# A change to a kernel

A Trainium2 kernel in Tile. Each change is traced through the code before it is run; then its result is given, and at the end why.

## The inputs

From the reference program:

~~~python
D_MODEL = 2048
BATCH = 1
SEQ = 512
DEPTH = 1
DEC_BATCH = 8
DEC_SEQ = 1
PAST_LEN = 256
PAGE_SIZE = 128
M_HEADS = 4
M_DK = 128
M_DV = 256
F_HEADS = 8
F_DH = 128
D_FF = 5632
CONV_W = 3
CHUNK = 128
Q_BLOCK = 128
NORM_EPS = 1e-6
M_QK = M_HEADS * M_DK
M_V = M_HEADS * M_DV
F_W = F_HEADS * F_DH
SPLIT_SIZES = (M_QK, M_QK, M_V, M_V, M_HEADS, M_HEADS, F_W, F_W, F_W, F_HEADS, D_MODEL, D_MODEL)
SPLIT_POINTS = tuple(sum(SPLIT_SIZES[:i + 1]) for i in range(len(SPLIT_SIZES) - 1))
P_IN = sum(SPLIT_SIZES)
IDX_M_FORGET = 5
IDX_F_FORGET = 9
kernel_name = 'hybrid_mlstm_fox_convffn_adaln_step'
~~~

The reference program's inputs, by name, type and shape:

~~~text
x_prompt: float32 [1, 512, 2048]
x_sample: float32 [8, 1, 2048]
c_prompt: float32 [1, 2048]
c_sample: float32 [8, 2048]
cache_k: float32 [1, 20, 128, 8, 128]
cache_v: float32 [1, 20, 128, 8, 128]
cache_logf: float32 [1, 20, 128, 8]
page_table: int32 [8, 2]
state_C: float32 [1, 8, 4, 256, 128]
state_n: float32 [1, 8, 4, 128]
state_m: float32 [1, 8, 4]
state_conv: float32 [1, 8, 2, 5632]
w_ada: float32 [1, 2048, 12288]
b_ada: float32 [1, 12288]
norm1_w: float32 [1, 2048]
w_in: float32 [1, 2048, 10256]
b_in: float32 [1, 10256]
m_hnorm_w: float32 [1, 1024]
f_qnorm_w: float32 [1, 128]
f_knorm_w: float32 [1, 128]
w_proj_a: float32 [1, 1024, 2048]
w_proj_b: float32 [1, 1024, 2048]
w_out: float32 [1, 2048, 2048]
norm2_w: float32 [1, 2048]
w_ffn_in: float32 [1, 2048, 11264]
conv_w: float32 [1, 3, 5632]
conv_b: float32 [1, 5632]
w_ffn_out: float32 [1, 5632, 2048]
~~~

## The kernel

This version passes the check below. Parts that the changes do not touch are left out, as marked.

~~~python
from contextlib import ExitStack
import numpy as np
import concourse.bass as bass
import concourse.tile as tile
from concourse import mybir
from concourse._compat import with_exitstack
from concourse.masks import make_identity
F32 = mybir.dt.float32
F32R = mybir.dt.float32r
BF16 = mybir.dt.bfloat16
I32 = mybir.dt.int32
AF = mybir.ActivationFunctionType
ALU = mybir.AluOpType
AX = mybir.AxisListType
P = 128
DM = 2048
KC = DM // P
SEQ = 512
NS = 8
N = SEQ + NS
HN = N // 2
# ... lines 22 to 34 left out
C_ADA = 0
# ... lines 36 to 51 left out
def tile_hybrid_step(ctx: ExitStack, tc: tile.TileContext, I, O):
    nc = tc.nc
    S, V, G, T = nc.scalar, nc.vector, nc.gpsimd, nc.tensor
    cp = ctx.enter_context(tc.tile_pool(name="cp", bufs=1))
    cm = tc.alloc_tile_pool(name="cm", bufs=1, side="right")
    wp = ctx.enter_context(tc.tile_pool(name="wp", bufs=2))
    hp = ctx.enter_context(tc.tile_pool(name="hp", bufs=2 * KC))
    sp = ctx.enter_context(tc.tile_pool(name="sp", bufs=33))
    tp = ctx.enter_context(tc.tile_pool(name="tp", bufs=4))
    pa = ctx.enter_context(tc.tile_pool(name="pa", bufs=2, space=bass.MemoryType.PSUM))
    pm = ctx.enter_context(tc.tile_pool(name="pm", bufs=4, space=bass.MemoryType.PSUM))
# ... lines 63 to 73 left out
    def pt(name, dt=F32):
        return sp.tile([P, 528], dt, tag="p", name=nm(name), bufs=8)
    def tiny(name):
        return tp.tile([P, 32], F32, tag="tiny", name=nm(name), bufs=12)
    def mm_ps(name):
        return pm.tile([P, 512], F32, tag="mm", name=nm(name))
    def acc_ps(name):
        return pa.tile([P, 2, 512], F32, tag="acc", name=nm(name))
    def dram(shape, name):
        return dp.tile(shape, F32, tag=nm(name), name=nm(name))
    def log_exp():
# ... lines 85 to 89 left out
    cs = const([P, KC, 32], "cs")
# ... lines 91 to 106 left out
    G.affine_select(mask_m, mask_m, pattern=[[1, P]], compare_op=ALU.is_ge, fill=NEG,
                    base=0, channel_multiplier=-1)
    mask_f = mconst([P, P], "mask_f", BF16)
    G.memset(mask_f, 0.0)
    G.affine_select(mask_f, mask_f, pattern=[[-1, P]], compare_op=ALU.is_ge, fill=NEG,
                    base=0, channel_multiplier=1)
# ... lines 113 to 125 left out
        return wp.tile([P, 1024], F32, tag="raw", name=nm("raw"), bufs=8)
    def wraw(src):
        raw = raw_tile()
        with tc.high_priority():
            nc.sync.dma_start(raw[:, :src.shape[1]], src)
        return raw
# ... lines 132 to 135 left out
        wh, wl = ((more[0] if more and turn[0] % 3 == 0 else wp).tile([P, 1024], F32R, tag=t, name=nm(t))
                  for t in ("wh", "wl"))
# ... lines 138 to 143 left out
    def wsplit(src, raw=None):
        with tc.high_priority():
            return wtwo([raw or wraw(src)], src.shape[1])
    def on(f, *a):
        return lambda: f(*a)
# ... lines 149 to 162 left out
    def dense(src, xs, name, raw=None):
        acc = acc_ps(name)
# ... lines 165 to 183 left out
            hi = hp.tile([P, 528], F32R, tag="hl", name=nm(name + "h"))
            lo = hp.tile([P, 528], F32R, tag="hl", name=nm(name + "l"))
# ... lines 186 to 196 left out
    class Pair:
# ... lines 198 to 218 left out
        def split(self, n):
            src = {1: (0, 0), 2: (0, 1), 4: (1, 1), 5: 1, 6: 2, 3: 4, 7: 3}[n]
            whole = None if isinstance(src, int) or self.early == 1 else self.s[src]
# ... lines 222 to 261 left out
    def run_pairs(units, early, late, start=None):
        loads = {2: {1: ((0, 0),), 2: ((1, 0), (1, 1)), 5: ((0, 1),)},
                 1: {1: ((0, 0),), 3: ((1, 0), (1, 1)), 5: ((0, 1),)}}[early]
        for t in range(-early if start is None else start, 7 * len(units) + 5):
            u, r = divmod(t, 7)
            now, nxt = (units[v] if 0 <= v < len(units) else None for v in (u, u + 1))
            if 0 <= u - 1 < len(units):
                units[u - 1].after(r + 7)
            if now:
                if r > 0:
                    now.take(now.order[r - 1])
                now.ahead(r)
            if nxt:
                if r in loads and now:
                    nxt.load(*loads[r])
                if r >= 7 - early:
                    nxt.ahead(r - 7)
            if t in late:
                late[t]()
            if now:
                now.product(now.order[r])
# ... lines 283 to 286 left out
        for ps, a, b in parts:
# ... lines 288 to 310 left out
        ps = [mm_ps("ms") for _ in range(2)]
# ... lines 312 to 322 left out
        ps = mm_ps(name)
        T.matmul(ps, sel[:, i:i + 1].to_broadcast([P, P]), rows[:, :SEQ], start=True, stop=True)
        return ps
    ada = const([P, 96, 9], "ada")
    def ada_mm(ps, steps, pinned):
        for g, (k, w, first, last) in enumerate(steps):
            ins = T.matmul(ps[32 * g:32 * g + 32, :], cs[:, k, :], w, start=first, stop=last, tile_position=(0, 32 * g))
            if pinned and g == 0:
                tc.keep_in_program_order(ins)
    def ada_out(ps, n):
        sb = cm.tile([P, 512], F32, tag="ads", name=nm("ads"))
        tc.keep_in_program_order(S.copy(sb[:, :n * P], ps[:, :n * P]))
        return sb
    def ada_turn(sb, n):
        p2 = mm_ps("adq")
        for j in range(n):
            T.transpose(p2[:, j * P:(j + 1) * P], sb[:, j * P:(j + 1) * P], ident)
        return p2[:, :n * P].rearrange("p (j g i) -> p j g i", j=n, g=4)
    def wide(c, n):
        return sv[:, c:c + n].unsqueeze(2).to_broadcast([P, n, 9])
    def ada_add_one(c0, n, ncol):
        dst = ada[:, c0:c0 + n, :]
        V.tensor_scalar(dst, dst, 1.0, None, op0=ALU.add)
        V.tensor_tensor(dst, dst, wide(ncol, n), op=ALU.mult)
    class First:
# ... lines 348 to 352 left out
        def load(self, end=KC):
            while self.todo:
# ... lines 355 to 363 left out
                for which in (SC1, SH1):
                    raw = (hp, sp)[tag == "s"].tile([P, 528], F32, tag=tag, name=nm("ar"))
# ... lines 366 to 370 left out
        def part(self, c0, n, s):
            w = n * P
            if s == 0:
                self.ps = mm_ps("adp")
# ... lines 375 to 382 left out
        def finish(self, c0, n):
            t = ada_turn(ada_out(self.ps, n), n)
            for i, which in enumerate((SC1, SH1)):
                d0 = which * 16 + c0
                dst = ada[:, d0:d0 + n, :]
# ... lines 388 to 395 left out
    def ada_steps(which):
        box = []
        col0 = which * DM
        def part(k):
            if k == 0:
                box.append(mm_ps("adp"))
            raw = [[wraw(I["w_ada"][i * P:(i + 1) * P, col0 + e * 1024:col0 + (e + 1) * 1024]) for e in range(2)]
# ... lines 403 to 408 left out
        def last():
            t = ada_turn(box[1], 4)
            c0 = which * 16
            dst = ada[:, c0:c0 + 16, :].rearrange("p (g j) i -> p j g i", g=4)
            bias = wide(C_ADA + c0, 16).rearrange("p (g j) i -> p j g i", g=4)
# ... lines 414 to 418 left out
    SH1, SC1, G1, SH2, SC2, G2 = range(6)
# ... lines 420 to 425 left out
    def scaled(dst, src, c, sc, halves=(0, 1)):
        a = sc * 16 + c
        c0, c1 = halves[0] * HN, min(SEQ, halves[-1] * HN + HN)
# ... lines 429 to 437 left out
    def load_group():
        if groups:
            c0, j0, m = groups.pop(0)
            raw = raw_tile()
# ... lines 442 to 444 left out
    for _ in range(4):
# ... lines 446 to 466 left out
    for i, (c0, n) in enumerate(phases):
# ... lines 468 to 471 left out
        for j in range(NPRE):
# ... lines 473 to 479 left out
            acc = acc_ps("pre")
# ... lines 481 to 486 left out
            acc = acc[:, :, :HN]
# ... lines 488 to 508 left out
    tc.keep_in_program_order(G.iota(io, pattern=[[0, 1]], base=0, channel_multiplier=1))
# ... lines 510 to 513 left out
    V.tensor_scalar(ptf, ptf, float(P), iof, op0=ALU.mult, op1=ALU.add)
# ... lines 515 to 519 left out
        V.tensor_scalar(t, ptf, 2.0, float(e), op0=ALU.mult, op1=ALU.add)
# ... lines 521 to 524 left out
        return G.indirect_dma_start(dst, None, src, bass.IndirectOffsetOnAxis(ap=idx, axis=0))
# ... lines 526 to 529 left out
    acc, gt, _ = w_in("gates")
    S.activation(z2(gt), acc, AF.Identity, bias=col(C_BG))
# ... lines 532 to 562 left out
        ps = mm_ps("ltp")
# ... lines 564 to 580 left out
        mm, m = cm[cur][:MH, :SEQ], cm[1 - cur][:MH, :SEQ]
# ... lines 582 to 585 left out
        S.activation(m, m, AF.Exp, scale=-1.0)
# ... lines 587 to 591 left out
        ps = mm_ps("aTp")
# ... lines 593 to 597 left out
        V.tensor_tensor(msr, igs, lfm, op=ALU.subtract)
        V.tensor_tensor(msr, msr, m0, op=ALU.max)
        V.tensor_tensor(msr, msr, lfm, op=ALU.add)
# ... lines 601 to 607 left out
        ps = mm_ps("scb")
# ... lines 609 to 617 left out
    def m_proj(kind):
        acc, t, n = w_in("m" + kind)
# ... lines 620 to 648 left out
        ps = mm_ps("ST")
# ... lines 650 to 661 left out
        ps = mm_ps("qkt")
# ... lines 663 to 687 left out
    def m_values(H, jj):
        ps = mm_ps("vtp")
# ... lines 690 to 696 left out
        S.copy(v3[:, :, :256], ps.rearrange("p (j c) -> p j c", j=2))
# ... lines 698 to 701 left out
        else:
            H.vr.append(halves_r(ps[:, :256], 256, 2))
    def m_states(H):
# ... lines 705 to 710 left out
        for bg_ in range(2):
            b0 = bg_ * 4
            qk_b = []
            for w in range(2):
                t = pt("qkb")
                nc.sync.dma_start(t[:, :512].rearrange("p (b d) -> p b d", b=4),
                                  dq[hh, b0:b0 + 4, w].partition_broadcast(P))
                qk_b.append(t[:, :512].rearrange("p (b d) -> p b d", b=4))
            for e in range(2):
                c0 = pt("c0")
                c3 = c0[:, :512].rearrange("p (b d) -> p b d", b=4)
                nc.sync.dma_start(c3, I["state_C"][hh, e, :, b0:b0 + 4, :])
                tmp = pt("tmp")
# ... lines 724 to 731 left out
    def m_den(H):
        psd = mm_ps("den")
        for j in range(NB - 1):
            for i, d in enumerate(H.dts[j]):
# ... lines 736 to 742 left out
        V.tensor_tensor(rd, rd, pse, op=ALU.max)
        V.reciprocal(rd, rd)
    def m_num(H, e):
        psn = mm_ps("num")
# ... lines 747 to 752 left out
        H.hm.append(t)
        if e == 1:
            H.dts = H.rd = H.vr = None
    def m_keys(H):
        ps = mm_ps("ktp")
# ... lines 758 to 762 left out
    def m_state(H):
        ps = mm_ps("Cp")
# ... lines 765 to 767 left out
        S.copy(cpo[:, :257], ps[:, :257])
        G.dma_start(O["Cp"][H.i], cpo[:, :257])
        H.kt = H.vt = None
    def m_tokens(H):
# ... lines 772 to 779 left out
        sq = [pt("sq") for _ in range(2)]
# ... lines 781 to 784 left out
    def m_out(H):
        r = rsqrt(sums_r(H.sq), 1.0 / 256)
        for e in range(2):
# ... lines 788 to 791 left out
            ya.append(split(sp, "s", t, "ya"))
        if H.i == MH - 1:
            G.dma_start(O["ns"], nso)
    def three(ps, w, x, first, last):
        for i, (a, b) in enumerate(((w[0], x[0]), (w[0], x[1]), (w[1], x[0]))):
            T.matmul(ps, a, b, start=(first and i == 0), stop=(last and i == 2))
    for hh in range(MH):
# ... lines 799 to 802 left out
        bg += [None, on(m_decay, H), on(m_rows, H), None, None, None]
        bg += [on(m_scores, H, j) for j in range(NB)] + [on(m_dots, H)]
        H.v = [m_proj("v"), m_proj("v")]
        bg += [None, on(m_values, H, 0), on(m_values, H, 1), on(m_states, H), None, on(m_den, H), None, on(m_bound, H),
               on(m_keys, H), None, None, None, on(m_num, H, 0), None, on(m_num, H, 1), None, on(m_state, H)]
        H.o = [m_proj("o"), m_proj("o")]
        bg += [None] * 12 + [on(m_tokens, H)] + [None] * 6 + [on(m_out, H)]
    dmg = dram([KC, P, N], "dmg")
    def w_gate(j, which):
        i = 1 + 24 + 24 + which * KC + j
        acc = dense(I["w_in"][i], h, "gate")
        sg = st("sgm")
        S.activation(z2(sg), acc, AF.Sigmoid, bias=col(C_BIN + i - 1))
# ... lines 816 to 819 left out
    while bg:
        sgs.append(w_gate(len(sgs), 0))
# ... lines 822 to 827 left out
    def h_sums(i):
        u = [pt("hu") for _ in range(2)]
        for t, c in zip(u, (i, 8 + i)):
            V.tensor_tensor(t[:, :N], h[c][0][:, :N].bitcast(F32), h[c][1][:, :N].bitcast(F32), op=ALU.add)
        b11, b12, b21, b22 = (t[:, o:o + HN] for t in u for o in (0, HN))
        V.tensor_tensor(b11, b11, b12, op=ALU.subtract)
        V.tensor_tensor(b12, b22, b12, op=ALU.subtract)
        V.scalar_tensor_tensor(b22, b22, -1.0, b11, op0=ALU.mult, op1=ALU.subtract)
        V.scalar_tensor_tensor(b21, b22, -1.0, b21, op0=ALU.mult, op1=ALU.subtract)
        for n, f in ((5, b11), (6, b22), (7, b12), (4, b21)):
            t = st("hf", F32R) if n in (5, 6) else pt("hf", F32R)
            hX[n][i] = hi, lo = parts_of(t)
            S.copy(hi, f)
# ... lines 841 to 846 left out
    class GatePair(Pair):
        def __init__(self, gates, order):
            self.gates = gates
            super().__init__([I["w_in"][49 + g] for g in gates], hX, order, 1)
        def temp(self, name):
            return pt(name)
# ... lines 853 to 858 left out
        def out(self, e):
            g = self.gates[e]
            parts = (self.tt[:, :HN], self.tg[:, :HN]) if e == 0 else (self.tg[:, HN:N], self.tt[:, HN:N])
            for z, t in enumerate(parts):
# ... lines 863 to 865 left out
                G.dma_start((dmg[g] if g < KC else dsg[g - KC])[:, o], t)
        def after(self, r):
# ... lines 868 to 870 left out
            if r == 7:
                S.activation(self.tg[:, HN:N], self.x, AF.Sigmoid, bias=b[1], scale=-1.0)
                self.pa = []
                for g in self.gates:
                    self.pa.append(pt("pao") if g < KC else None)
                    if g < KC:
                        nc.sync.dma_start(self.pa[-1][:, :N], dmg[g])
            if r == 8:
                S.activation(self.tt[:, HN:N], self.tt[:, HN:N], AF.Sigmoid, bias=b[1], scale=-1.0)
                S.activation(self.tt[:, :HN], self.tt[:, :HN], AF.Sigmoid, bias=b[0])
                S.activation(self.tg[:, :HN], self.tg[:, :HN], AF.Sigmoid, bias=b[0])
# ... lines 882 to 887 left out
    class ValuePair(GatePair):
        def __init__(self, heads):
            self.heads = heads
            self.chunks = [25 + 3 * hh + 2 for hh in heads]
            Pair.__init__(self, [I["w_in"][i] for i in self.chunks], hX, ORDER, 1)
        def out(self, e):
            hh = self.heads[e]
            parts = (self.tt[:, :HN], self.tg[:, :HN]) if e == 0 else (self.tg[:, HN:N], self.tt[:, HN:N])
            for z, t in enumerate(parts):
# ... lines 897 to 899 left out
        def after(self, r):
# ... lines 901 to 903 left out
            if r == 7:
                S.activation(self.tg[:, HN:N], self.x, AF.Identity, bias=b[1], scale=-1.0)
            if r == 8:
                S.activation(self.tt[:, HN:N], self.tt[:, HN:N], AF.Identity, bias=b[1], scale=-1.0)
                S.activation(self.tt[:, :HN], self.tt[:, :HN], AF.Identity, bias=b[0])
                S.activation(self.tg[:, :HN], self.tg[:, :HN], AF.Identity, bias=b[0])
# ... lines 910 to 915 left out
    units = [GatePair(gates[2 * i:2 * i + 2], ORDER if i else ORDER1) for i in range(len(gates) // 2)]
    units[2:2] = [ValuePair((2 * i, 2 * i + 1)) for i in range(FH // 2)]
    early = {}
    for j in range(KC):
        if j == KC - 3:
            early = {c: wraw(I["w_pa"][c]) for c in range(j, KC)}
        if j == KC - 2:
            units[0].load((0, 0), (1, 0))
        if j == KC - 1:
            units[0].load((1, 1), (0, 1))
        acc = dense(I["w_pa"][j], ya, "pa", raw=early.pop(j, None))
        if j == KC - 1:
            with tc.high_priority():
                units[0].split(1)
                units[0].total(1)
                units[0].total(2)
        if j < NG:
            t = sgs[j]
            V.tensor_tensor(z2(t), acc, z2(t), op=ALU.mult)
        else:
            t = pt("pao")
            S.copy(z2(t), acc)
        G.dma_start(dmg[j], t[:, :N])
# ... lines 939 to 944 left out
    T, V, S = (Ordered(tc, e) for e in (T, V, S))
# ... lines 946 to 950 left out
    run_pairs(units, 1, {}, 0)
    hX = units = t = None
    T, V, S = nc.tensor, nc.vector, nc.scalar
# ... lines 954 to 961 left out
    psb = mm_ps("sbias")
# ... lines 963 to 980 left out
    def f_norm(t, nw, out):
        parts = sums_r(out.sq)
        r, u = st("rr"), pt("rt")
        for ps, a, b in parts:
            S.activation(r[:, a:b], ps, AF.Ln, scale=1.0 / DK, bias=eps)
        S.activation(r[:, :N], r[:, :N], AF.Exp, scale=-0.5)
        S.activation(u[:, :N], r[:, :N], AF.Square, scale=(0.5 / DK) ** 0.5)
        for ps, a, b in parts:
# ... lines 989 to 996 left out
    def f_norm_q(H):
        if H.i == 0:
            log_exp()
# ... lines 1000 to 1002 left out
    def f_square(H, t):
        sq = pt("sq")
        S.activation(sq[:, :N], t[:, :N], AF.Square)
        H.sq = parts_r(sq, V)
    def f_values(H):
        ps = mm_ps("vtp")
# ... lines 1009 to 1012 left out
        S.copy(H.last[:, :P], ps[:, 3 * P:])
    def f_forget(H):
        psb = spread(R["nF"], H.i, "nFb")
        H.nf = st("nfb")
        S.copy(H.nf[:, :SEQ], psb)
    def f_scores(H, i):
        n = (i + 1) * P
        ps = mm_ps("fS")
# ... lines 1021 to 1029 left out
        S.activation(s[:, :n], s[:, :n], AF.Exp, bias=sm[:, 0:1], accum_out=sm[:, 1:2])
        V.reciprocal(sm[:, 1:2], sm[:, 1:2])
        V.tensor_scalar(s[:, :n], s[:, :n], sm[:, 1:2], None, op0=ALU.mult)
        H.p.append(s)
        if i == NB - 1:
            H.q = H.k = H.v = H.qr = H.kr = H.nf = None
    def f_turn(H, j):
        w = SEQ - j * P
        ps = mm_ps("fPT")
# ... lines 1039 to 1041 left out
        H.pt[j] = split(sp, "s", ps, "fp", w)
        if j == 1:
            S.copy(H.last[:, P:2 * P], ps[:, w:w + P])
    def f_attend(H, j):
        if j == 0:
            H.y = mm_ps("fy")
        o = slice(j * P, (j + 1) * P)
        if j < NB - 1:
            three(H.y[:, j * P:], [t[:, o] for t in H.vt], [t[:, :SEQ - j * P] for t in H.pt.pop(j)], j == 0, False)
# ... lines 1051 to 1053 left out
        yf.append(st("yf"))
        S.copy(yf[-1][:, :SEQ], H.y)
        H.vt = H.last = H.y = None
    def f_proj(H, i):
        wi[0] = 25 + 3 * H.i + i
        acc, t, n = w_in("fi")
        S.activation(z2(t), acc, AF.Identity, bias=col(C_BIN + n - 1))
# ... lines 1061 to 1067 left out
    def s_rows(e):
        ps = mm_ps("qSt")
        T.transpose(ps[:32, :P], qS[:, e].rearrange("p b h -> p (b h)"), ident)
        qrow = pt("qrow")
        V.tensor_copy(qrow[:32, :P], ps[:32, :P])
        nc.sync.dma_start(dqf[e].rearrange("b (h d) -> (b h) d", h=4), qrow[:32, :P])
    def s_load(i):
        e, b = divmod(i, NS)
        qb = pt("qb")
        nc.sync.dma_start(qb[:, :512], dqf[e, b].partition_broadcast(P))
        kps = [pt("kp") for _ in range(NPG)]
        W.k[i] = qb, kps
        for g, kp in enumerate(kps):
            gather(kp[:, :512], I["cache_k"], idx_h[e][:, b * NPG + g:b * NPG + g + 1])
    def s_scores(i):
        e, b = divmod(i, NS)
        qb, kps = W.k.pop(i)
        v = Ordered(tc, nc.vector)
        for g, kp in enumerate(kps):
# ... lines 1087 to 1090 left out
        V.tensor_tensor(sc, sc, sbias, op=ALU.add)
    def s_softmax():
        pqk = pt("pqk")[:, :64]
        V.tensor_tensor(pqk.rearrange("p (b e h) -> p e b h", b=NS, e=2), qS, kS, op=ALU.mult)
        ps = mm_ps("sS")
# ... lines 1096 to 1101 left out
        S.activation(pp[:64, :257], ps[:64, :257], AF.Exp, bias=sm[:64, 0:1], accum_out=sm[:64, 1:2])
        V.reciprocal(sm[:64, 1:2], sm[:64, 1:2])
        V.tensor_scalar(pp[:64, :257], pp[:64, :257], sm[:64, 1:2], None, op0=ALU.mult)
    def s_weights():
        ps = mm_ps("sPT")
# ... lines 1107 to 1116 left out
    def s_gather(i):
        e, g, b = i // 8 % 2, i // 4 % 2, i // 16 * 4 + i % 4
        W.v[i] = (pt if i // 4 % 2 else st)("vp")
        gather(W.v[i][:, :512], I["cache_v"], idx_h[e][:, b * NPG + g:b * NPG + g + 1])
    def s_attend(n):
        g = n % 2
        if g == 0:
            W.o = mm_ps("sO")
        for b4 in range(4):
            T.matmul(W.o[32 * b4:32 * b4 + 32, :], W.pz[:, g, n // 4 * 4 + b4, :], W.v.pop(n * 4 + b4)[:, :512],
                     start=(g == 0), stop=(g == NPG - 1), tile_position=(0, 32 * b4))
        if g == 1:
            W.ob = pt("ob")
            S.copy(W.ob[:, :512], W.o)
    def s_heads(i):
        bg4, e = divmod(i, 2)
        ob = W.ob
        ps = mm_ps("sOT")
# ... lines 1135 to 1142 left out
    def at(chunk, k, f, *a):
        plan.setdefault(chunk * KC + k, []).append(on(f, *a))
    heads = []
    for hh in range(FH):
        H = Head()
        H.i, H.p, H.pt = hh, [], {}
        heads.append(H)
# ... lines 1150 to 1162 left out
    for e, c in enumerate((7, 15)):
# ... lines 1164 to 1192 left out
    bg += [on(run, plan[i]) if i in plan else None for i in range(max(plan) + 1)]
# ... lines 1194 to 1201 left out
    mg = [None] * KC
    calls[:] = 0, 0, 1
    def fetch_gate(j):
        mg[j] = st("sgm")
        nc.sync.dma_start(mg[j][:, :N], dsg[j])
    for j in range(NB2, KC):
        if j == NB2 + 3:
            calls[:] = 0, 1, 5
        mg[j] = w_gate(j, 1)
# ... lines 1211 to 1214 left out
    for hh in range(FH):
        hi, lo = yf[hh]
        S.copy(hi[:, SEQ:N], yS[:, :, hh])
        V.tensor_tensor(lo[:, SEQ:N], yS[:, :, hh], hi[:, SEQ:N].bitcast(F32), op=ALU.subtract)
    h = None
    mX = {n: [None] * 8 for n in range(1, 8)}
    def hl_parts(pool, tag, src, n=N):
        hi, lo = (pool.tile([P, 528], F32R, tag=tag, name=nm("mf")) for _ in range(2))
        S.copy(hi[:, :n], src[:, :n])
        V.tensor_tensor(lo[:, :n], src[:, :n], hi[:, :n].bitcast(F32), op=ALU.subtract)
        return [(hi[:, o:o + HN], lo[:, o:o + HN]) for o in (0, HN)]
    def m_first(i):
        a = mg[i]
# ... lines 1228 to 1236 stand in the diff
        V.scalar_tensor_tensor(b22, b22, -1.0, b11, op0=ALU.mult, op1=ALU.subtract)
        V.scalar_tensor_tensor(b21, b22, -1.0, b21, op0=ALU.mult, op1=ALU.subtract)
        mX[5][i], mX[7][i] = hl_parts(hp, "hl", a)
        for n, f in ((6, b22), (4, b21)):
            t = (st if i == 7 else pt)("mf", F32R)
            hi, lo = mX[n][i] = parts_of(t)
            S.copy(hi, f)
            V.tensor_tensor(lo, f, hi.bitcast(F32), op=ALU.subtract)
            if i < 7:
                G.dma_start(dxf[i + 8 * (n == 4)][:, :N], t[:, :N])
        mg[i] = mg[8 + i] = None
    dx2, dxa = dram([KC, P, N], "dx2"), dram([KC, P, N], "dxa")
    neg = {}
    class AddPair(Pair):
        def fetch(self, src):
            self.x2 = []
            for e in range(2):
                self.x2.append(self.x2_tile())
                nc.sync.dma_start(self.x2[e][:, :N], src(self.c + e))
        def add(self, e, z, t):
            x2, a = self.x2[e], self.which * 16 + self.c + e
            c0, c1 = z * HN, min(SEQ, z * HN + HN)
            V.scalar_tensor_tensor(x2[:, c0:c1], t[:, :c1 - c0],
                                   neg[self.which][:, self.c + e:self.c + e + 1] if e else ada[:, a, 0:1],
                                   x2[:, c0:c1], op0=ALU.mult, op1=ALU.add)
            if z:
                g = tiny("gs")
                V.tensor_tensor(g[:, :NS], t[:, SEQ - HN:HN], ada[:, a, 1:9], op=ALU.mult)
# ... lines 1265 to 1277 left out
    def negative(which):
        neg[which] = tiny("ng")
        V.tensor_scalar(neg[which][:, :KC], ada[:, which * 16:which * 16 + KC, 0], -1.0, None, op0=ALU.mult)
    def scale2(u, t, c):
        a = SC2 * 16 + c
        S.activation(u[:, :SEQ], t[:, :SEQ], AF.Identity, scale=ada[:, a, 0:1])
        V.tensor_tensor(u[:, SEQ:N], t[:, SEQ:N], ada[:, a, 1:9], op=ALU.mult)
    tot = []
    class WoPair(AddPair):
        which = G1
        def __init__(self, c):
            super().__init__([I["w_out"][c + e] for e in range(2)], mX, ORDER if c else ORDER1, 2)
# ... lines 1290 to 1292 left out
        def ahead(self, r):
            super().ahead(r)
            if r == 0:
                self.fetch(lambda c: I["xT"][:, c, :])
        def done(self, e):
# ... lines 1298 to 1301 left out
            if tot:
                sq = pt("sq")
                S.activation(sq[:, :N], x2[:, :N], AF.Square)
                G.dma_start(tot[0][:, :N], sq[:, :N], accum_op=ALU.add)
            else:
                tot.append(st("tot"))
                S.activation(tot[0][:, :N], x2[:, :N], AF.Square)
            u = pt("u")
# ... lines 1310 to 1316 left out
                return
            if r == 7:
                self.add(1, 0, self.x)
                self.done(0)
            if r == 8:
                self.done(1)
                self.__dict__.clear()
        def end(self, step):
            if step == 0:
                self.add(1, 0, self.x)
            if step == 1:
                super().c11()
                self.done(0)
                self.done(1)
    units = [WoPair(c) for c in range(0, KC, 2)]
    order = [j for i in range(8) for j in (i, 8 + i)]
    early = {}
    for n, j in enumerate(order):
        if n == KC - 3:
            early = {c: wraw(I["w_pb"][c]) for c in order[n:]}
        if n == KC - 2:
            assert not pending
            flush()
            b0 = SH2 * 16
            V.tensor_tensor(ada[:, b0:b0 + 16, 1:9], ada[:, b0:b0 + 16, 1:9],
                            ada[:, b0:b0 + 16, 0:1].to_broadcast([P, 16, NS]), op=ALU.subtract)
            dsh = tiny("dsh")
            V.tensor_tensor(dsh[:, :8], ada[:, b0 + 8:b0 + 16, 0], ada[:, b0:b0 + 8, 0], op=ALU.subtract)
            negative(G1)
            cm.release()
            cf = tc.alloc_tile_pool(name="cf", bufs=1, side="right")
            units[0].load((0, 0), (0, 1))
        if n == KC - 1:
# ... lines 1350 to 1357 stand in the diff
            turn[0] = 0
            with tc.high_priority():
                units[0].split(1)
                units[0].total(1)
                units[0].total(2)
# ... lines 1363 to 1373 stand in the diff
    def products(out, parts, k0, n, xs, zs, last):
        wh, wl = parts
        for k in range(k0, k0 + n):
            xh, xl = xs[k]
            o = slice((k - k0) * P, (k - k0 + 1) * P)
            for i, (a, b) in enumerate(((wh, xh), (wh, xl), (wl, xh))):
                for z in zs:
                    T.matmul(out[z], a[:, o], b[:, z * HN:(z + 1) * HN], start=(k == 0 and i == 0),
                             stop=(k == last and i == 2))
    raws = {}
    def load2(u, o, e):
        raws[u, o, e] = wraw(I["w_fi"][u + o * KF][:, e * 1024:(e + 1) * 1024])
    def parts2(u, o, e):
        return wtwo([raws.pop((u, o, e))], 1024)
    T, V, S = (Ordered(tc, e) for e in (T, V, S))
    xa, ws = [None] * KC, []
    W2 = units[-1]
    for n in (6, 4):
        for i in range(7):
            t = st("mf", F32R)
            G.dma_start(t[:, :N], dxf[i + 8 * (n == 4)][:, :N])
            mX[n][i] = parts_of(t)
    def fetch_xa(cs):
        for c in cs:
            xa[c] = st("xa")
            nc.sync.dma_start(xa[c][:, :N], dxa[c])
    def half_squares(z):
        a, b = z * HN, (z + 1) * HN
        if z:
            W2.sq = [pt("sq") for _ in range(2)]
        for e in range(2):
            S.activation(W2.sq[e][:, a:b], W2.x2[e][:, a:b], AF.Square)
    def half_norm(z):
        a, b = z * HN, (z + 1) * HN
        ps = mm_ps("ms")[:, :HN]
        for i, (w, t) in enumerate(((onesr, W2.tot[0]), (onesr, W2.tot[1]), (ones, W2.sq[0]), (ones, W2.sq[1]))):
            T.matmul(ps, w, t[:, a:b], start=(i == 0), stop=(i == 3))
        rsqrt([(ps, a, b)], 1.0 / DM, r2)
    def tot_parts():
        W2.tot = parts_r(tot.pop(), V)
# ... lines 1414 to 1422 stand in the diff
    def form():
        n = n_form[0]
        n_form[0] += 1
        in_hp = n % 2 or n < 8 if n < 32 else n < 32 + 20
        return hp.tile([P, 528], F32R, tag="hl", name=nm("bf")) if in_hp else st("bf", F32R)
    stc = cf.tile([P, KF, 2, NS], F32, tag="stc", name="stc")
    nc.sync.dma_start(stc, I["state_conv"])
    cvp = cf.tile([P, KF, 2], F32, tag="cvp", name="cvp")
    dff = dram([KF, P, N], "dff")
    def conv_start(f, at):
        c = st("cc")
        S.activation(c[:, :N], at[:, 2:2 + N], AF.Identity, scale=col(C_CW + 2 * KF + f), bias=col(C_CB + f))
# ... lines 1435 to 1445 left out
    def new_at():
        at = st("at")
        G.memset(at[:, 0:2], 0.0)
        return at
    X = {n: [None] * 8 for n in range(1, 8)}
    hb = {}
    def features(e, z, between={}):
        c0, c2 = z * HN, (z + 1) * HN
        first = (e, z) == (0, 1)
        for j in range(8 + 2):
            i = e * 8 + j
            if j < 8:
                u = xa[i]
                V.tensor_tensor(u[:, c0:c2], u[:, c0:c2], r2[:, c0:c2], op=ALU.mult)
                if z:
                    (V if i == 0 else G).tensor_tensor(u[:, SEQ:N], u[:, SEQ:N], ada[:, b0 + i, 1:9], op=ALU.add)
                hb[i, z] = form()
                S.activation(parts_of(hb[i, z])[0], u[:, c0:c2], AF.Identity, bias=shift(i))
# ... lines 1464 to 1468 left out
    acc = [[[t[:, z, :HN] for z in range(2)] for t in (acc_ps("fa"), acc_ps("fg"))]]
    def beside(some, e, z, ks=range(8)):
        for k in ks:
            for u, o, w in some:
                n = len([1 for x in done if x == (u, o, z)])
                done.append((u, o, z))
                three_of(acc[u][o][z], w, k * P, parts_of(hb[e * 8 + k, z]), n == 0, n == KC - 1)
    def eight(u, o, e, zs, w):
        for z in zs:
# ... lines 1478 to 1488 stand in the diff
        c = part.pop(f)
        S.activation(c[:, :N], c[:, :N], AF.Gelu_apprx_tanh)
        for z in range(2):
            o = slice(z * HN, (z + 1) * HN)
            V.tensor_tensor(c[:, o], acc[f][1][z], c[:, o], op=ALU.mult)
        acc[f] = None
        G.dma_start(dff[f], c[:, :N])
    def sums_of(i):
        a, b = xa[i], xa[8 + i]
        b11, b12, b21, b22 = a[:, :HN], a[:, HN:N], b[:, :HN], b[:, HN:N]
        V.tensor_tensor(b11, b11, b12, op=ALU.subtract)
# ... lines 1500 to 1502 left out
    def sum_parts(n):
        src = [{5: xa[i][:, :HN], 7: xa[i][:, HN:N], 4: xa[8 + i][:, :HN], 6: xa[8 + i][:, HN:N]}[n] for i in range(8)]
        for j in range(8 + 1):
            if j < 8:
                X[n][j] = parts_of(form())
                hi = X[n][j][0]
                if n == 6:
                    S.mul(hi, src[j], -1.0)
                else:
                    S.copy(hi, src[j])
            if j >= 1:
                hi, lo = X[n][j - 1]
                if n == 6:
                    V.scalar_tensor_tensor(lo, src[j - 1], -1.0, hi.bitcast(F32), op0=ALU.mult, op1=ALU.subtract)
                else:
                    V.tensor_tensor(lo, src[j - 1], hi.bitcast(F32), op=ALU.subtract)
# ... lines 1519 to 1524 stand in the diff
    beside(some, 0, 1, range(4, 8))
# ... lines 1526 to 1536 stand in the diff
    for e in range(2):
        xa[KC - 2 + e] = st("xa")
        scale2(xa[KC - 2 + e], W2.x2[e], KC - 2 + e)
# ... lines 1540 to 1549 stand in the diff
        X[1][i], X[2][i], X[3][i] = (parts_of(hb[q]) for q in ((i, 0), (8 + i, 0), (8 + i, 1)))
    r2 = None
    sums_of(0)
    whole_conv(0)
    w0 = parts2(2, 0, 0)
    load2(1, 1, 1)
    eight(1, 0, 1, (0, 1), w)
# ... lines 1557 to 1567 stand in the diff
    w = parts2(1, 1, 1)
    load2(2, 1, 1)
# ... lines 1570 to 1579 stand in the diff
    whole_gate(1)
    sum_parts(6)
    w0 = None
    class FfnPair(Pair):
        def __init__(self, f, order):
            super().__init__((I["w_fi"][f], I["w_fi"][KF + f]), X, order, 2)
            self.f = f
        def c11(self):
            V.tensor_tensor(self.at[:, 2:2 + HN], self.z, self.tt[:, :HN], op=ALU.add)
        def c12(self):
            self.at = new_at()
# ... lines 1591 to 1605 left out
    class Whole:
        def __init__(self, f0):
            self.f0, self.fs, self.raw, self.w, self.acc = f0, [], {}, {}, {}
        def features(self, i):
            t = pt("fr")
            nc.sync.dma_start(t[:, :N], dff[self.f0 + i])
            self.raw["f", i] = t
        def split_features(self, i):
            t = self.raw.pop(("f", i))
            hi, lo = (hp.tile([P, 528], F32R, tag="hl", name=nm("fe")) if i < 2 else st("fe", F32R) for _ in range(2))
            S.copy(hi[:, :N], t[:, :N])
            V.tensor_tensor(lo[:, :N], t[:, :N], hi[:, :N].bitcast(F32), op=ALU.subtract)
            self.fs.append((hi, lo))
        def load(self, c):
            if c < KC:
                self.raw[c] = wraw(I["w_fo"][c][:, self.f0 * P:(self.f0 + NR) * P])
        def split(self, c):
            if c < KC:
                self.w[c] = wtwo([self.raw.pop(c)], NR * P)
        def products(self, c):
            out = self.acc[c] = [mm_ps("fo")[:, :HN] for _ in range(2)]
            products(out, self.w.pop(c), 0, NR, self.fs, (0, 1), NR - 1)
            if c == KC - 1:
                self.fs = None
        def out(self, c):
            t = pt("fo")
            acc = self.acc.pop(c)
            for z in range(2):
                S.activation(t[:, z * HN:(z + 1) * HN], acc[z], AF.Identity, scale=ada[:, G2 * 16 + c, 0:1])
            V.tensor_tensor(t[:, SEQ:N], acc[1][:, SEQ - HN:], ada[:, G2 * 16 + c, 1:9], op=ALU.mult)
            G.dma_start(dx2[c], t[:, :N], accum_op=ALU.add)
        def turn(self, c):
# ... lines 1638 to 1641 left out
            for _ in range(2 if c % 3 == 1 else 1):
                if self.forms:
                    self.forms.pop(0)()
            self.products(c)
        def begin(self, t):
            def a():
                for c in range(3):
                    self.load(c)
                for i in range(2):
                    self.features(i)
            def b(i):
                def f():
                    self.split_features(i)
                    self.split_features(i + 1)
                    for j in (i + 2, i + 3):
                        if j < NR:
                            self.features(j)
                    if i + 2 == NR:
                        self.forms.pop(0)()
                        self.split(0)
                        self.split(1)
                return f
            return {t - 5: a, t - 3: b(0), t - 2: b(2), t - 1: b(4), **{t + c: on(self.turn, c) for c in range(5)}}
    def forms_of(f0):
        fX = {n: [None] * 8 for n in range(1, 8)}
        raw, b4 = {}, []
        def load(i):
            if i < 8:
                raw[i] = [pt("fr") for _ in range(2)]
                for t, f in zip(raw[i], (f0 + i, f0 + 8 + i)):
                    nc.sync.dma_start(t[:, :N], dff[f])
        def hl(n, i):
            return st("ff", F32R) if n == 5 or n == 6 and i % 2 else hp.tile([P, 528], F32R, tag="hl", name=nm("ff"))
        def low(hi, lo, src):
            V.tensor_tensor(lo, src, hi.bitcast(F32), op=ALU.subtract)
        def one(i):
            if i < 8:
                a, b = raw[i]
                fX[1][i] = parts_of(hl(1, i))
                S.copy(fX[1][i][0], a[:, :HN])
                hi, lo = hl(2, i), hl(2, i)
                S.copy(hi[:, :N], b[:, :N])
                fX[2][i], fX[3][i] = ((hi[:, o:o + HN], lo[:, o:o + HN]) for o in (0, HN))
                raw[i] += [hi, lo]
            if i > 0:
                a, b, hi, lo = raw.pop(i - 1)
# ... lines 1688 to 1690 left out
        def two(i):
            a, b, hi, lo = raw[i]
# ... lines 1693 to 1698 left out
            if i % 2 == 0:
                b4.append(st("b4"))
            V.scalar_tensor_tensor(b4[-1][:, i % 2 * HN:i % 2 * HN + HN], b22, -1.0, b21, op0=ALU.mult, op1=ALU.subtract)
            hi, lo = hl(5, i), hl(5, i)
            S.copy(hi[:, :N], a[:, :N])
            fX[5][i], fX[7][i] = ((hi[:, o:o + HN], lo[:, o:o + HN]) for o in (0, HN))
            fX[6][i] = parts_of(hl(6, i))
            S.copy(fX[6][i][0], b22)
            raw[i][2:] = [hi, lo]
        def last(j):
# ... lines 1709 to 1711 left out
            S.copy(hi[:, :N], t[:, :N])
# ... lines 1713 to 1715 left out
        steps = [on(load, 0)]
        for i in range(8):
            steps += [on(one, i), on(two, i)]
        return fX, steps + [on(one, 8)], [on(last, j) for j in range(4)]
    class FoPair(AddPair):
        which = G2
        def __init__(self, c, f0, fX):
            super().__init__([I["w_fo"][c + e][:, f0 * P:(f0 + 16) * P] for e in range(2)], fX, ORDER, 2)
            self.c, self.end = c, f0 + 16 == KF
        def x2_tile(self):
            return hp.tile([P, 528], F32, tag="hl", name=nm("x2"))
# ... lines 1727 to 1741 left out
    def units_of(whole, f0):
        fX, whole.forms, last = forms_of(f0)
        return [FoPair(c, f0, fX) for c in range(0, KC, 2)], last
    def rest_of(whole, units, last):
        for c in range(5, KC - 2):
            whole.turn(c)
            if c == KC - 4:
                units[0].load((0, 0), (1, 0), (1, 1))
        units[0].load((0, 1))
# ... lines 1751 to 1787 stand in the diff
    units, last = pairs1
    run_pairs(units, 2, {**rest_of(whole[0], units, last), **whole[1].begin(7 * len(units))})
    units, last = pairs2
    run_pairs(units, 2, rest_of(whole[1], units, last))
    cf.release()
_OUTS = {
    "yT": [P, KC, N], "kT": [P, FH, N], "vT": [P, FH, N], "lf": [FH, N],
    "Cp": [MH, P, 257], "mp": [MH, 1], "Cs": [MH, 2, P, NS, P], "ns": [P, MH, NS], "ms": [MH, NS],
    "cvp": [P, KF, 2], "cvs": [P, KF, 2, NS],
}
def _pack(inp):
# ... lines 1799 to 1808 left out
    d["w_ada"] = a["w_ada"][0]
    wi, bi = a["w_in"][0], a["b_in"][0]
    gate = np.zeros((DM, P), f)
    bg = np.zeros((P,), f)
    for dst, src, n in ((0, 3072, 4), (32, 3076, 4), (64, 6152, 8)):
        gate[:, dst:dst + n] = wi[:, src:src + n]
        bg[dst:dst + n] = bi[src:src + n]
    order = []
    for h in range(MH):
        order += [h * 128, 512 + h * 128, 1024 + h * 256, 1152 + h * 256, 2048 + h * 256, 2176 + h * 256]
    for h in range(FH):
        order += [3080 + h * 128, 4104 + h * 128, 5128 + h * 128]
    order += [6160 + j * 128 for j in range(32)]
    cols = np.concatenate([np.arange(o, o + P) for o in order])
# ... lines 1823 to 1843 left out
def _unpack(o):
    y = o["yT"].transpose(2, 1, 0).reshape(N, DM)
# ... lines 1846 to 1861 left out
def kernel(**inputs):
# ... lines 1863 to 1866 left out
    I = {k: nc.dram_tensor("in_" + k, v.shape, mybir.dt.from_np(v.dtype), kind="ExternalInput").ap()
         for k, v in arrays.items()}
    O = {k: nc.dram_tensor("out_" + k, s, F32, kind="ExternalOutput").ap() for k, s in _OUTS.items()}
    with tile.TileContext(nc) as tc:
        tile_hybrid_step(tc, I, O)
    r = _run(nc, [{"in_" + k: v for k, v in arrays.items()}], core_ids=[0])
    return _unpack({k: r.results[0]["out_" + k] for k in _OUTS})
~~~

## The check

Each version is built for the chip and then run in the instruction-level simulator with its race detector on. The run must end, and the outputs must be finite and agree with the reference within bounds. A version can fail by a data race, a semaphore race, a deadlock, NaN or inf, wrong values, a read of memory that it has not written, or a refusal by the build. The simulator fills memory that was never written with NaN and refuses most reads of bytes that still belong to an earlier tile. Tile gives a tile its slot at its first write; tiles of one tag take their slots in the order in which the code first writes them, while other ready work may be reordered; a deadlock over slots is found when the kernel is built.

## Change 1, to the kernel above

~~~diff
--- before.py
+++ after.py
@@ -1228,9 +1228,12 @@
         hi, lo = mX[1][i] = parts_of(st("mf", F32R))
         S.copy(hi, a[:, :HN])
         V.tensor_tensor(lo, a[:, :HN], hi.bitcast(F32), op=ALU.subtract)
-    def m_forms(i):
+    def m_second(i):
+        mX[2][i], mX[3][i] = hl_parts(hp, "hl", mg[8 + i])
+    def m_forms(i, second=True):
         a, b = mg[i], mg[8 + i]
-        mX[2][i], mX[3][i] = hl_parts(hp, "hl", b)
+        if second:
+            m_second(i)
         b11, b12, b21, b22 = (t[:, o:o + HN] for t in (a, b) for o in (0, HN))
         V.tensor_tensor(b11, b11, b12, op=ALU.subtract)
         V.tensor_tensor(b12, b22, b12, op=ALU.subtract)
@@ -1350,8 +1353,9 @@
             units[0].load((1, 0), (1, 1))
         if n % 2 == 0 and n // 2 + 2 < NB2:
             fetch_gate(n // 2 + 2)
-        old = pt("mgo")
-        nc.sync.dma_start(old[:, :N], dmg[j])
+        if n >= KC - 2:
+            old = pt("mgo")
+            nc.sync.dma_start(old[:, :N], dmg[j])
         acc = dense(I["w_pb"][j], yf, "pb", raw=early.pop(j, None))
         if n == KC - 1:
             more.append(cf)
@@ -1363,11 +1367,17 @@
                 turn[0] = 2
                 units[0].split(2)
         V.tensor_tensor(z2(mg[j]), acc, z2(mg[j]), op=ALU.mult)
-        V.tensor_tensor(mg[j][:, :N], mg[j][:, :N], old[:, :N], op=ALU.add)
-        if j < 8:
-            m_first(j)
+        if n < KC - 2:
+            G.dma_start(mg[j][:, :N], dmg[j], accum_op=ALU.add)
         else:
-            m_forms(j - 8)
+            V.tensor_tensor(mg[j][:, :N], mg[j][:, :N], old[:, :N], op=ALU.add)
+        for i in order[n - 1:n] + order[n:] * (n == KC - 1):
+            if i < 8:
+                m_first(i)
+            elif i < KC - 1:
+                m_forms(i - 8)
+            else:
+                m_second(7)
     yf = old = None
     def shift(c):
         return ada[:, b0 + c, 0:1]
@@ -1414,9 +1424,32 @@
     def first_weights(o):
         ws.append(parts2(0, o, 0))
         load2(1, o, 0)
+    box = {}
+    def g2_load(k):
+        box["raw"] = [[wraw(I["w_ada"][i * P:(i + 1) * P, G2 * DM + e * 1024:G2 * DM + (e + 1) * 1024])
+                       for e in range(2)] for i in (k, k + 1)]
+    def g2_product(k):
+        if k == 0:
+            box["ps"] = mm_ps("adp")
+        for i, t in zip((k, k + 1), box.pop("raw")):
+            ada_mm(box["ps"], [(i, t[g // 2][:, g % 2 * 512:(g % 2 + 1) * 512], i == 0, i == KC - 1) for g in range(4)],
+                   False)
+        if k < KC - 2:
+            g2_load(k + 2)
+    def g2_out():
+        box["sb"] = pt("ads")
+        S.copy(box["sb"][:, :512], box.pop("ps"))
+    def g2_turn():
+        t = ada_turn(box.pop("sb"), 4)
+        c0 = G2 * 16
+        dst = ada[:, c0:c0 + 16, :].rearrange("p (g j) i -> p j g i", g=4)
+        bias = wide(C_ADA + c0, 16).rearrange("p (g j) i -> p j g i", g=4)
+        for j in range(4):
+            V.tensor_tensor(dst[:, j], t[:, j, :, :9], bias[:, j], op=ALU.add)
+        negative(G2)
     r2 = st("rr")
     run_pairs(units, 2, {
-        9: log_exp, 50: lambda: fetch_xa(range(8)), 51: lambda: (load2(0, 0, 0), load2(0, 1, 0)), 53: tot_parts,
+        0: lambda: m_forms(7, False), 9: log_exp, 52: lambda: g2_load(0), 50: lambda: fetch_xa(range(8)), 51: lambda: (load2(0, 0, 0), load2(0, 1, 0)), 53: tot_parts,
         54: lambda: (first_weights(0), half_squares(1)), 55: lambda: (first_weights(1), half_norm(1))}, 0)
     mX = units = None
     n_form = [0]
@@ -1478,11 +1511,15 @@
             beside([(u, o, w)], e, z)
     done = []
     part = {}
-    def whole_conv(f):
-        at = new_at()
+    def whole_copy(f):
+        part[f] = at = new_at()
         for z in range(2):
             S.copy(at[:, 2 + z * HN:2 + (z + 1) * HN], acc[f][0][z])
         acc[f][0] = None
+    def whole_conv(f):
+        if f not in part:
+            whole_copy(f)
+        at = part[f]
         part[f] = conv_start(f, at)
         conv_end(f, at, part[f])
     def whole_gate(f):
@@ -1519,6 +1556,7 @@
     features(0, 1, {0: lambda: W2.end(0), 2: lambda: W2.end(1), 3: lambda: half_squares(0), 6: lambda: ws.append(parts2(1, 0, 0))})
     load2(0, 0, 1)
     some = [(0, 0, ws[0]), (0, 1, ws[1])]
+    g2_product(0)
     beside(some, 0, 1, range(4))
     half_norm(0)
     acc.append([[mm_ps("fb")[:, :HN] for z in range(2)] for o in range(2)])
@@ -1526,11 +1564,13 @@
     fetch_xa(range(8, KC - 2))
     eight(1, 0, 0, (1,), ws[2])
     features(0, 0)
+    g2_product(2)
     beside(some, 0, 0)
     eight(1, 0, 0, (0,), ws[2])
     ws = some = None
     w = parts2(1, 1, 0)
     load2(0, 1, 1)
+    g2_product(4)
     eight(1, 1, 0, (1, 0), w)
     some = [(0, 0, parts2(0, 0, 1))]
     load2(1, 0, 1)
@@ -1540,10 +1580,12 @@
     W2.__dict__.clear()
     features(1, 1, {3: lambda: some.append((0, 1, parts2(0, 1, 1)))})
     load2(2, 0, 0)
+    g2_product(6)
     beside(some, 1, 1)
     w = parts2(1, 0, 1)
     load2(2, 1, 0)
     features(1, 0)
+    g2_product(8)
     beside(some, 1, 0)
     some = None
     for i in range(8):
@@ -1557,11 +1599,13 @@
     whole_gate(0)
     sums_of(1)
     acc.append([[t[:, z, :HN] for z in range(2)] for t in (acc_ps("fa"), acc_ps("fg"))])
+    g2_product(10)
     eight(2, 0, 0, (1, 0), w0)
     w0 = parts2(2, 1, 0)
     load2(2, 0, 1)
     for i in range(2, 4):
         sums_of(i)
+    g2_product(12)
     eight(2, 1, 0, (1, 0), w0)
     for i in range(8):
         hb.pop((i, 1))
@@ -1570,10 +1614,13 @@
     for i in range(4, 6):
         sums_of(i)
     whole_conv(1)
+    g2_product(14)
     eight(1, 1, 1, (0, 1), w)
+    g2_out()
     w0 = parts2(2, 0, 1)
     for i in range(6, 8):
         sums_of(i)
+    g2_turn()
     eight(2, 0, 1, (0, 1), w0)
     w = parts2(2, 1, 1)
     sum_parts(5)
@@ -1751,37 +1798,14 @@
         late = {-2: on(whole.turn, KC - 2), -1: on(whole.turn, KC - 1)}
         late.update({r: on(lambda r: (r == 0 and whole.out(KC - 1), last[r]()), r) for r in range(4)})
         return late
-    box = {}
-    def g2_load(k):
-        box["raw"] = [pt("ar") for _ in range(4)]
-        for g, t in enumerate(box["raw"]):
-            nc.sync.dma_start(t[:, :512], I["w_ada"][k * P:(k + 1) * P, G2 * DM + g * 512:G2 * DM + (g + 1) * 512])
-    def g2_product(k):
-        if k == 0:
-            box["ps"] = mm_ps("adp")
-        ada_mm(box["ps"], [(k, t[:, :512], k == 0, k == KC - 1) for t in box.pop("raw")], False)
-    def g2_out():
-        box["sb"] = pt("ads")
-        S.copy(box["sb"][:, :512], box.pop("ps"))
-    def g2_turn():
-        t = ada_turn(box.pop("sb"), 4)
-        c0 = G2 * 16
-        dst = ada[:, c0:c0 + 16, :].rearrange("p (g j) i -> p j g i", g=4)
-        bias = wide(C_ADA + c0, 16).rearrange("p (g j) i -> p j g i", g=4)
-        for j in range(4):
-            V.tensor_tensor(dst[:, j], t[:, j, :, :9], bias[:, j], op=ALU.add)
-        negative(G2)
-    g2 = {}
-    for k in range(KC):
-        g2.update({7 * (4 + 2 * k) + 2: on(g2_load, k), 7 * (4 + 2 * k) + 5: on(g2_product, k)})
-    g2.update({7 * 36: g2_out, 7 * 36 + 2: g2_turn})
     units = [FfnPair(f, ORDER1 if f == 3 else ORDER) for f in range(3, KF)]
     units[0].load((0, 0), (1, 0), (1, 1), (0, 1))
     whole = [Whole(0), Whole(KF // 2)]
     pairs1, pairs2 = units_of(whole[0], NR), units_of(whole[1], KF // 2 + NR)
-    run_pairs(units, 2, {-2: lambda: eight(2, 1, 1, (0, 1), w), -1: lambda: (whole_conv(2), sum_parts(7)),
-                         0: lambda: whole_gate(2), 3: lambda: sum_parts(4),
-                         **g2, **whole[0].begin(7 * len(units))})
+    run_pairs(units, 2, {-2: lambda: eight(2, 1, 1, (0, 1), w), -1: lambda: whole_copy(2),
+                         1: lambda: whole_conv(2), 2: lambda: sum_parts(7), 3: lambda: whole_gate(2),
+                         4: lambda: sum_parts(4),
+                         **whole[0].begin(7 * len(units))})
     G.dma_start(O["cvp"], cvp)
     G.dma_start(O["cvs"], stc)
     X = xa = hb = acc = units = w = None
~~~

### Trace

1. The hunks, in order.
 - m_second is split from m_forms. It touches hp tag "hl" and mg[8+i].
 - The w_pb loop: `old` (tag "p") stays only for n >= 14. Other trips use an accumulating DMA from dmg[j] into mg[j]. The forms are made one trip late.
 - g2_load, g2_product, g2_out and g2_turn move before the w_out pairs. Loads become four [P,1024] tiles of tag "raw" (8 bufs). The sum stays in one "mm" PSUM tile. Late steps 0 and 52 are added.
 - whole_copy is split from whole_conv (tag "s", acc[f][0]).
 - Calls of g2_product at k = 0, 2, ..., 14, then g2_out and g2_turn, go among the first FFN products.
 - The old g2 block and its late entries go; the late steps of the FFN run are renumbered.

2. The delayed forms, by trips. `order` is 0, 8, 1, 9, ..., 7, 15.
 - n=0: `order[n - 1:n]` is order[-1:0], which is empty.
 - n=1 gives [0], so m_first(0). n=2 gives [8], so m_forms(0), with mg[0] and mg[8] both final.
 - n=14 gives order[13:14] = [14], so m_forms(6).
 - n=15 gives [7] plus [15], so m_first(7), then m_second(7), since 15 is not below KC - 1.

 The rest of pair 7 runs as `0: lambda: m_forms(7, False)`. In run_pairs `late[t]()` stands before `now.product(now.order[r])`, so mX[4..7][7] exist before the first product. Between those points mg[7] and mg[15] are only read. The following loop refills mX[6] and mX[4] for `range(7)`, leaving index 7 to m_forms. This closes.

3. The accumulating DMA: `G.dma_start(mg[j][:, :N], dmg[j], accum_op=ALU.add)`. The Trainium skill, on DMA, allows accumulation only from the GpSimd queue, and this is that queue, fp32 on both sides, into SBUF. It also warns that nothing holds the bytes between the DMA's read and its write. Does anything else touch mg[j] meanwhile? The preceding V.tensor_tensor writes it and the next trip's m_first or m_forms reads it. Both touch the same tile, so Tile makes each wait. For n = 14 and 15 `old` is written by the sync DMA before the add. This closes.

4. Slots of tag "s" (33, the bufs of sp, if st adds no override; its definition is left out). When the fourteen "mf" reloads are written, live tiles include 8 of mX[1], 14 reloads, mg[7], mg[15], tot and r2: 26. Two of mX[4] and mX[6] join at t=0, making 28, and then the two mg tiles go. x2_tile of WoPair is left out, so the total cannot be completed. Growth is two tiles for a short time.

5. Tag "raw", 8 bufs. At t=51 load2 writes two; at t=52 g2_load(0) writes four. At t=54 and 55 each parts2 pops one and each load2 adds one, so six remain beside whatever the last w_out unit still holds. That unit's splits come before the loads at t=54 and 55 in program order. In g2_product(0) the pop and matmuls precede `g2_load(k + 2)`, so four leave before four arrive. No stall that cannot clear shows here.

6. The operand shapes. raw[i][g // 2][:, g % 2 * 512 : ...] gives [P,512] for each g of 0..3, and the destination is ps[32g:32g+32, :512], one bank. Column blocks 0..3 map to the four 512-wide quarters of the 2048 columns, as the old g*512 did. `first` is i == 0 in each group. Groups in different quadrants of one bank are independent by the skill's PSUM page. This closes.

7. PSUM slots. Pool pa has bufs=2 with tiles [P,2,512], which is 4 banks. Pool pm has bufs=4, and mm_ps returns tag "mm" with no override, which is 4 more. All 8 banks are taken, so "mm" has exactly four slots. Old g2 took its one "mm" tile only inside the FFN pair run, after the first three chunks had begun to finish. How many "mm" tiles are live at the new place?

8. Walk from the first call.
 - `g2_product(0)`: `box["ps"] = mm_ps("adp")`, first written by the k=0 matmuls. One live, until `S.copy(box["sb"][:, :512], box.pop("ps"))` in g2_out.
 - `half_norm(0)`: one "ms" tile, released after rsqrt reads it.
 - `acc.append([[mm_ps("fb")[:, :HN] for z in range(2)] for o in range(2)])`: four separate tiles, acc[1][0][0..1] and acc[1][1][0..1].
 - `eight(1, 0, 0, (1,), ws[2])` first writes acc[1][0][1]: two live.
 - `eight(1, 0, 0, (0,), ws[2])` first writes acc[1][0][0]: three live.
 - `g2_product(4)` continues into adp.
 - `eight(1, 1, 0, (1, 0), w)` first writes acc[1][1][1]: four live. Then z=0 first writes acc[1][1][0]: a fifth tile on four slots.

9. Can one of the other four be released before that write? Question one: does adp end earlier? Its products 6, 8, 10, 12 and 14 and g2_out all stand after `eight(1, 1, 0, ...)`. Its last matmul is in g2_product(14), and g2_out follows `eight(1, 1, 1, ...)`. No.

 Question two: does acc[1][0] end earlier? It is read by whole_copy, called from `whole_conv(1)`, which stands after `sums_of` for i = 4 and 5. Before that, `eight(1, 0, 1, (0, 1), w)` must add the second eight k's, since `beside` stops only at `n == KC - 1`. That too is after the stalled write. No.

 Question three: does acc[1][1][1] end earlier? Its own remaining products are in eight(1,1,1), later still, and whole_gate(1) reads it after those. No.

10. Could the scheduler reorder around it? `T, V, S = (Ordered(tc, e) for e in (T, V, S))` is in force from before the w_out pairs, and its body is left out; its name and the use of tc.keep_in_program_order point to TensorE program order. Then the queue stops at the k=0 matmul of acc[1][1][0], and everything that would free a slot is behind it.

 If the order were free, adp would still need all sixteen k's loaded through the 8 "raw" slots. Those slots are taken in written order with the load2 tiles between, and parts2 of those tiles passes through the shared weight slots, one of which the stalled `w` holds.

11. Was the old code within four? Without adp, the four fb tiles fit exactly after "ms" was released. The old count agrees with bufs=4, so the reading of the tag holds.

12. Remaining places. whole_copy(2) at -1 sets part[2], and whole_conv(2) at 1 finds it; whole_gate(2) at 3 pops it after conv_start has replaced it with c. X[7] and X[4] are formed at steps 2 and 4, where products 7 and 4 come later only if ORDER1 says so; that tuple is left out. negative(G2) now precedes FoPair by far. `box` is emptied by pops in sequence.

13. Weighing. The operands, indices and accumulating DMA close. The bank count does not: five tiles of tag "mm" must live together on four slots, and each release depends on work behind the waiting write. This follows from the code order and not from timing, so the build's slot search is expected to find a cycle before any simulation runs.

Verdict before the run: it deadlocks (chance of passing: 4 in 100).

### Result

The version deadlocked.

~~~text
DeadlockException: Deadlock detected!
Tile fb2751_18602 (needed by I-18830, InstMatmult from kernel.py::50) is waiting for a slot of tag 'mm' of pool 'pm' (bufs=4); all of that tag's slots are held by adp2741_18546, fb2749_18600, fb2750_18601, fb2752_18603.
Tile wh2798_18976 (needed by I-18978, InstTensorCopy from kernel.py::50) is waiting for a slot of tag 'wh' of pool 'wp' (bufs=2); all of that tag's slots are held by wh2771_18784, wh2778_18854.
Tile raw2796_18924 (needed by I-18925, InstDMACopy from kernel.py::130) is waiting for a slot of tag 'raw' of pool 'wp' (bufs=8); all of that tag's slots are held by raw2774_18798, raw2775_18800, raw2776_18802, raw2777_18804, raw2780_18858, raw2793_18910, raw2794_18920, raw2795_18922.
If the tiles on a line above must be live at the same time, raise bufs= for their tag or give some of them another tag.
  line 1894, in kernel: with tile.TileContext(nc) as tc:
~~~

## Trying a fix

Steps 8 and 9 found it: adp2741 and fb2749, fb2750, fb2752 hold the four 'mm' slots, and fb2751 is the fifth tile. The waits for wh2798 and raw2796 likely follow. The sum must be closed before `eight(1, 1, 0, (1, 0), w)`, since no bank is free there.

~~~diff
--- before.py
+++ after.py
@@ -1438,5 +1438,5 @@
             g2_load(k + 2)
     def g2_out():
-        box["sb"] = pt("ads")
+        box["sb"] = raw_tile()
         S.copy(box["sb"][:, :512], box.pop("ps"))
     def g2_turn():
@@ -1561,15 +1561,22 @@
     half_norm(0)
     acc.append([[mm_ps("fb")[:, :HN] for z in range(2)] for o in range(2)])
+    g2_product(2)
     beside(some, 0, 1, range(4, 8))
     fetch_xa(range(8, KC - 2))
+    g2_product(4)
     eight(1, 0, 0, (1,), ws[2])
+    g2_product(6)
     features(0, 0)
-    g2_product(2)
+    g2_product(8)
     beside(some, 0, 0)
+    g2_product(10)
     eight(1, 0, 0, (0,), ws[2])
+    g2_product(12)
     ws = some = None
     w = parts2(1, 1, 0)
     load2(0, 1, 1)
-    g2_product(4)
+    g2_product(14)
+    g2_out()
+    g2_turn()
     eight(1, 1, 0, (1, 0), w)
     some = [(0, 0, parts2(0, 0, 1))]
@@ -1581,10 +1588,8 @@
     features(1, 1, {3: lambda: some.append((0, 1, parts2(0, 1, 1)))})
     load2(2, 0, 0)
-    g2_product(6)
     beside(some, 1, 1)
     w = parts2(1, 0, 1)
     load2(2, 1, 0)
     features(1, 0)
-    g2_product(8)
     beside(some, 1, 0)
     some = None
@@ -1600,5 +1605,4 @@
     sums_of(1)
     acc.append([[t[:, z, :HN] for z in range(2)] for t in (acc_ps("fa"), acc_ps("fg"))])
-    g2_product(10)
     eight(2, 0, 0, (1, 0), w0)
     w0 = parts2(2, 1, 0)
@@ -1606,5 +1610,4 @@
     for i in range(2, 4):
         sums_of(i)
-    g2_product(12)
     eight(2, 1, 0, (1, 0), w0)
     for i in range(8):
@@ -1615,11 +1618,8 @@
         sums_of(i)
     whole_conv(1)
-    g2_product(14)
     eight(1, 1, 1, (0, 1), w)
-    g2_out()
     w0 = parts2(2, 0, 1)
     for i in range(6, 8):
         sums_of(i)
-    g2_turn()
     eight(2, 0, 1, (0, 1), w0)
     w = parts2(2, 1, 1)
~~~

Before `eight(1, 1, 0, (1, 0), w)` at most two fb tiles, adp and the transposed tile share four banks, and both of the latter end there. Tag "raw" peaks at six of eight beside what the last w_out unit still holds, and the copy of the sum takes one after the last product has freed four, which spares tag "p". The risk left is a fault the deadlock hid: tag "s" around the late forms, or the product order in ORDER1 against the renumbered steps. Chance of passing: 77 in 100.

The patched version passed the check.

The run confirms the patch for the check; the patched version was not run on a chip. The patch cures the fault, but gives up spreading `g2_product` over the later products. "The sum must be closed before" is too strong: by the count of tag "mm" it could also open after `whole_conv(1)`, which frees two "mm" tiles. That `raw_tile()` spares a full tag "p" rests on left-out lines, and no run tested it alone. The peak for tag "raw" rests on them too, since what the last w_out unit holds at late step 52 is not printed.

## Why change 1 failed

The rule is in the code and is repeated in the message: `pm` has `bufs=4`, every `mm_ps` tile takes tag "mm", and slots go at first writes. A set of tiles that must live together may not outnumber the slots.

Before the change the sum was formed inside the FFN pair run, with its first product at step 33. The four fb tiles were given up by then, so they never met it.

On a chip. The build stops while the instructions are being ordered, so no program exists and nothing reaches a chip.

The trace in hindsight. The trace's forecast was right. Steps 7, 8 and 9 decided it and hold.

Step 4 is false: "tot and r2: 26". r2 is first written at late step 55 and tot is made inside the pair run, so at the reloads the listed tiles come to 8 + 14 + 2 = 24, and the later "making 28" should be 26.

Step 10 rests on the left-out body of Ordered; the result settles only that the build found no order that escapes. Steps 4, 5 and 12 lean on left-out lines (st and x2_tile, the last w_out unit's raws, ORDER1). The patched version leaves those parts of the change as they were and passes, so none of them hid a fault that the check sees.

To carry over. When an accumulator with a long life is moved into a stretch that already uses all slots of its tag, list the tiles live at each first write in code order, and check whether any release stands before the write that needs one slot more.
